# Rotary-embedding kernel: last tile split into a whole-row part and a part moved in half-row runs, with the unrotated halves copied from input to output in DRAM

A Trainium2 kernel in Tile, reviewed for correctness before it was run.

## The reference

~~~python
import numpy as np
def setup_inputs():
    batch, seq, heads, dim = (16, 512, 16, 64)
    return {'x': np.random.randn(batch, seq, heads, dim).astype(np.float32), 'cos': np.random.randn(seq, dim // 2).astype(np.float32), 'sin': np.random.randn(seq, dim // 2).astype(np.float32)}
def reference(x: np.ndarray, cos: np.ndarray, sin: np.ndarray) -> np.ndarray:
    batch, seq, heads, dim = x.shape
    half_dim = dim // 2
    x1, x2 = (x[..., :half_dim].copy(), x[..., half_dim:].copy())
    cos = cos[None, :, None, :].copy()
    sin = sin[None, :, None, :].copy()
    rotated_first = x1[..., :half_dim // 2] * cos[..., :half_dim // 2] - x1[..., half_dim // 2:] * sin[..., :half_dim // 2]
    rotated_second = x1[..., :half_dim // 2] * sin[..., :half_dim // 2] + x1[..., half_dim // 2:] * cos[..., :half_dim // 2]
    return np.concatenate([rotated_first, rotated_second, x2], axis=-1).astype(np.float32)
import numpy as _np_drawn
_drawn = setup_inputs
def setup_inputs():
    _np_drawn.random.seed(70126179)
    return _drawn()
~~~

## The kernel before

This version passed the check below.

~~~python
from contextlib import ExitStack
import concourse.bass as bass
import concourse.tile as tile
from concourse import bass_utils, mybir
from concourse._compat import with_exitstack
@with_exitstack
def kernel_body(
    ctx: ExitStack,
    tc: tile.TileContext,
    x: bass.AP,
    cos: bass.AP,
    sin: bass.AP,
    out: bass.AP,
):
    nc = tc.nc
    fp32 = mybir.dt.float32
    P = 128
    B, S, H, D = x.shape
    Q = D // 4
    HF = D // 2
    K = 16
    T = B * S // (P * K)
    PB = S // K
    REP = P // PB
    R = H * D
    NS = 3
    KC = K // 2
    KM = 13
    xf = x.rearrange("b s h d -> (b s h d)").rearrange("(t p f) -> t p f", t=T, p=P)
    of = out.rearrange("b s h d -> (b s h d)").rearrange("(t p f) -> t p f", t=T, p=P)
    cosf = cos.rearrange("(p k) j -> p (k j)", k=K)
    sinf = sin.rearrange("(p k) j -> p (k j)", k=K)
    const_pool = ctx.enter_context(tc.tile_pool(name="const", bufs=1))
    b_pool = ctx.enter_context(tc.tile_pool(name="bp", bufs=1, space=bass.MemoryType.PSUM))
    ring = const_pool.tile([P, NS, K, H, D], fp32)
    stage = const_pool.tile([P, 2, K, HF], fp32)
    spun = const_pool.tile([P, 2 * K, Q], fp32)
    packed = const_pool.tile([PB, 2 * K, Q], fp32)
    table = const_pool.tile([P, 2, K, 2, Q], fp32)
    def rows(t, lo, hi):
        return ring[:, t % NS, lo:hi].rearrange("p k h d -> p (k h d)")
    def load(t, lo=0, hi=K):
        return nc.sync.dma_start(out=rows(t, lo, hi), in_=xf[t, :, lo * R : hi * R])
    def store(t, lo=0, hi=K, queue=nc.sync):
        return queue.dma_start(out=of[t, :, lo * R : hi * R], in_=rows(t, lo, hi))
    nc.vector.memset(stage[:, :, :, 0:Q], 0.0)
    spread = stage.rearrange("(j b) t k i -> j b t (k i)", b=REP)
    nc.gpsimd.dma_start(out=spread[:, 0, 0], in_=cosf)
    nc.gpsimd.dma_start(out=spread[:, 0, 1], in_=sinf)
    load(0)
    load(1)
    load(2, 0, KC)
    PQ = PB // REP
    nc.vector.stream_shuffle(
        out=spun[:],
        in_=stage.rearrange("p t k j -> p (t k) j")[:, :, 0:Q],
        mask=[j % PQ * REP for j in range(PB)],
    )
    for q in reversed(range(REP)):
        n = PQ * (q + 1)
        nc.vector.tensor_copy(out=packed[0:n], in_=spun[q * PB : q * PB + n])
    for r in range(REP):
        nc.vector.tensor_copy(
            out=table[r * PB : (r + 1) * PB].rearrange("p t k c j -> p (t k) c j"),
            in_=packed.unsqueeze(2).to_broadcast((PB, 2 * K, 2, Q)),
        )
    C = table[:, 0].rearrange("p k c j -> p k (c j)")
    Sn = table[:, 1].rearrange("p k c j -> p k (c j)")
    def rotate(t, lo, hi):
        x1 = ring[:, t % NS, lo:hi, :, 0:HF]
        c = C[:, lo:hi].unsqueeze(2).to_broadcast((P, hi - lo, H, HF))
        s = Sn[:, lo:hi].unsqueeze(2).to_broadcast((P, hi - lo, H, HF))
        b_full = b_pool.tile([P, KC, H, HF], fp32, name="b_t")
        b_t = b_full[:, 0 : hi - lo]
        nc.vector.tensor_mul(out=b_t, in0=x1, in1=s)
        nc.vector.tensor_mul(out=x1, in0=x1, in1=c)
        nc.vector.tensor_sub(
            out=x1[:, :, :, 0:Q], in0=x1[:, :, :, 0:Q], in1=b_t[:, :, :, Q:HF]
        )
        return nc.vector.tensor_add(
            out=x1[:, :, :, Q:HF], in0=x1[:, :, :, Q:HF], in1=b_t[:, :, :, 0:Q]
        )
    rotate(0, 0, KC)
    rotate(0, KC, K)
    store(0)
    load(2, KC, K)
    load(3)
    rotate(1, 0, KC)
    rotate(1, KC, K)
    behind_loads = store(1)
    rotate(2, 0, KC)
    near = rotate(2, KC, KM)
    rotate(2, KM, K)
    store(2, queue=nc.gpsimd)
    tc.add_manual_dep(
        behind_loads.ins,
        near.ins.name,
        mybir.DependencyInfo(mybir.DependencyClass.Sync, mybir.DependencyReason.DATA),
        reason="the store follows the loads at the DMA engines",
    )
    rotate(3, 0, KC)
    rotate(3, KC, K)
    store(3)
_INS = ['x', 'cos', 'sin']
_OUTS = [((16, 512, 16, 64), 'float32')]
def kernel(**inputs):
    import numpy as _np
    import concourse.bacc as _bacc
    import concourse.tile as _tile
    from concourse import mybir as _mybir
    from concourse.bass_utils import run_bass_kernel_spmd as _run
    nc = _bacc.Bacc("TRN2", target_bir_lowering=False, num_devices=1)
    arrays, args = {}, []
    for name in _INS:
        a = _np.ascontiguousarray(inputs[name])
        if a.dtype.kind in "iu":
            a = a.astype(_np.int64)
        arrays[f"in_{name}_dram"] = a
        args.append(nc.dram_tensor(f"in_{name}_dram", a.shape, _mybir.dt.from_np(a.dtype), kind="ExternalInput").ap())
    for i, (shape, dtype) in enumerate(_OUTS):
        dt = _mybir.dt.from_np(_np.dtype(dtype))
        args.append(nc.dram_tensor(f"out_{i}_dram", shape, dt, kind="ExternalOutput").ap())
    with _tile.TileContext(nc) as tc:
        kernel_body(tc, *args)
    r = _run(nc, [arrays], core_ids=[0])
    got = tuple(r.results[0][f"out_{i}_dram"] for i in range(len(_OUTS)))
    return got[0]
~~~

## The change

The change shortens the tail of the kernel by moving less of the last tile through SBUF. Rows 0 to 10 of tile 3 are loaded, rotated and stored whole as before. For rows 10 to 16 only the first half of each head enters SBUF, is rotated and is stored, while the untouched second half is copied straight from `x` to `out`. Manual edges hold these 128-byte transfers until the large store of tile 3 is done, so that they have the DMA engines to themselves.

~~~diff
--- before.py
+++ after.py
@@ -42,8 +42,14 @@
     def load(t, lo=0, hi=K):
         return nc.sync.dma_start(out=rows(t, lo, hi), in_=xf[t, :, lo * R : hi * R])
     def store(t, lo=0, hi=K, queue=nc.sync):
         return queue.dma_start(out=of[t, :, lo * R : hi * R], in_=rows(t, lo, hi))
+    split = "t p (k h c d) -> t p k h c d"
+    xs = xf.rearrange(split, k=K, h=H, c=2)
+    os_ = of.rearrange(split, k=K, h=H, c=2)
+    ring_s = ring.rearrange("p n k h (c d) -> p n k h c d", c=2)
+    KS = 10
+    parts = [(KS, 13), (13, K)]
     nc.vector.memset(stage[:, :, :, 0:Q], 0.0)
     spread = stage.rearrange("(j b) t k i -> j b t (k i)", b=REP)
     nc.gpsimd.dma_start(out=spread[:, 0, 0], in_=cosf)
     nc.gpsimd.dma_start(out=spread[:, 0, 1], in_=sinf)
@@ -83,9 +89,9 @@
     rotate(0, 0, KC)
     rotate(0, KC, K)
     store(0)
     load(2, KC, K)
-    load(3)
+    load(3, 0, KS)
     rotate(1, 0, KC)
     rotate(1, KC, K)
     behind_loads = store(1)
     rotate(2, 0, KC)
@@ -98,10 +104,32 @@
         mybir.DependencyInfo(mybir.DependencyClass.Sync, mybir.DependencyReason.DATA),
         reason="the store follows the loads at the DMA engines",
     )
     rotate(3, 0, KC)
-    rotate(3, KC, K)
-    store(3)
+    rotate(3, KC, KS)
+    whole = store(3, 0, KS)
+    for lo, hi in parts:
+        short = nc.gpsimd.dma_start(
+            out=ring_s[:, 3 % NS, lo:hi, :, 0], in_=xs[3, :, lo:hi, :, 0]
+        )
+        tc.add_manual_dep(
+            short.ins,
+            whole.ins.name,
+            mybir.DependencyInfo(mybir.DependencyClass.Sync, mybir.DependencyReason.DATA),
+            reason="the short runs have the DMA engines to themselves",
+        )
+    for lo, hi in parts:
+        straight = nc.gpsimd.dma_start(out=os_[3, :, lo:hi, :, 1], in_=xs[3, :, lo:hi, :, 1])
+        tc.add_manual_dep(
+            straight.ins,
+            whole.ins.name,
+            mybir.DependencyInfo(mybir.DependencyClass.Sync, mybir.DependencyReason.DATA),
+            reason="the short runs have the DMA engines to themselves",
+        )
+    for lo, hi in parts:
+        rotate(3, lo, hi)
+    for lo, hi in parts:
+        nc.gpsimd.dma_start(out=os_[3, :, lo:hi, :, 0], in_=ring_s[:, 3 % NS, lo:hi, :, 0])
 _INS = ['x', 'cos', 'sin']
 _OUTS = [((16, 512, 16, 64), 'float32')]
 def kernel(**inputs):
     import numpy as _np
~~~

## The check

The check is the build for the chip, then a run in the instruction-level simulator with its race detector on. The run must end, and the outputs must be finite and agree with the reference within bounds. The ways it can end:

A. it passes
B. a data race: two accesses to the same memory (SBUF, PSUM or DRAM) that nothing orders, a PSUM bank conflict among them
C. a semaphore race: a wait that different increments can meet, or an increment or clear that is not ordered with a wait and can change what the wait sees
D. deadlock or hang: instructions wait on each other for ever, whether the build finds the cycle, the simulator stops, or the run times out
E. NaN or inf turns up in an output or on the way
F. wrong values: finite, but they differ from the reference by more than the check allows
G. a read of memory that was never written or still holds another tile's data, or an access out of bounds
H. the build refuses the kernel: no space, an operand or instruction that the hardware rules do not allow, or a check of the builder such as low-precision accumulation
I. the chip stops the program with an error

## The review, before the run

**Shapes and views.** `xf` is [4, 128, 16384]. `split` with k=16, h=16, c=2 leaves d=32, which equals HF. `xs[3, :, lo:hi, :, 0]` and `ring_s[:, 0, lo:hi, :, 0]` are both [128, 3, 16, 32]. The k step of 1024 is 16 × 64, so k and h fold into one dimension of 48. The last dimension is contiguous on both sides. `rotate(3, lo, hi)` addresses `ring[:, 0, lo:hi, :, 0:HF]`, exactly the bytes that the short loads write.

**Output coverage of tile 3.** `store(3, 0, KS)` writes rows 0–9 whole. The `straight` copies write c=1 of rows 10–12 and 13–15. The last loop writes c=0 of the same rows. Every element is written once, and no two writes share a byte. The reference passes `x2` through unchanged, so copying it from `x` is right.

**Uninitialised or stale reads.** After the change, c=1 of rows 10–15 in slot 0 still holds tile 0. Nothing reads it: `whole` stops at row 10, `rotate` touches only `0:HF`, and the final stores take c=0. Rows 8–9 come from `load(3, 0, KS)`, so `rotate(3, KC, KS)` reads loaded data.

**Ring slot 0 reuse.** Earlier users of rows 10–15 are `load(0)`, `rotate(0, ...)` and `store(0)`. The short loads overlap `store(0)`'s read and get that dependency. They also wait on `whole`, which waits on tile 3's rotates, on `load(3, 0, KS)` and so on `store(0)`. Each later rotate reads what its short load wrote, and each final store reads what its rotate wrote; both are tracked through `ring`. Final store (10, 13) may overlap rotate (13, 16), but the row ranges are disjoint.

**Direction of the manual edges.** The old edge, `behind_loads.ins` with `near.ins.name`, makes the store wait for the later rotate; only that reading fits its reason string. The new ones therefore make `short` and `straight` wait for `whole`, which was traced earlier. Even the opposite direction has no cycle: `whole` would wait for transfers that need only `store(0)` or nothing.

**Deadlock.** Sync carries three loads, `store(0)`, two loads, `store(1)` and `whole`. `store(1)` waits for `near`, whose input `load(2, KC, K)` is ahead of it. The GpSimd queue carries the tables, `store(2)`, two short, two straight and two final DMAs, each waiting only on earlier work. `b_t` has one slot, but its rotates run in code order on VectorE, and no release depends on a later tile.

**Semaphores.** SWDGE transfers go from 3 to 9. If eight completion lanes are used in turn, the ninth reuses the lane of the `cos` load. That load's waiter, the shuffle, precedes the table and every rotate, hence the last store. HWDGE transfers stay at 8.

**Descriptors.** Each new DMA has 128 × 48 = 6144 runs of 128 bytes, 384 per engine over 16 engines. The Trainium skill's page on debugging hangs warns of too many descriptors for the Pool queue's 16 KiB-per-partition carveout. Sixteen partitions of 16-byte descriptors hold 16384 per direction, so one DMA fits. Several queued together exceed that and rely on ring space being recycled.

**Space.** No tile is added: SBUF stays at 192 + 4 + 2 + 2 + 4 = 204 KiB, and `b_t` still fills PSUM's 16 KiB.

**Numerics.** The arithmetic is the same fp32 sequence in smaller row groups.

**Least trust.** The GpSimd transfers of 128-byte runs deserve the least, above all the DRAM-to-DRAM `straight` copies. Their writes to `out` interleave with those of the final stores, and no data dependency orders the two sets. That is safe if overlap is judged by bytes: c=0 and c=1 alternate every 128 bytes and never meet. A coarse interval test, or a builder limit on such patterns, is the remaining risk.

A 81%, B 6%, C 1%, D 3%, E 0.5%, F 1.5%, G 1%, H 5%, I 1%.

Forecast: A

## The result

The version passed the check. It also gave the right result on a Trainium2 chip.

## Which parts matter

Each of these was run through the same check:

- the change without its part at lines 87 to 87 (from `load(3)`) of the kernel before: passed the check
- the change without its part at lines 102 to 103 (from `rotate(3, KC, K)`) of the kernel before: gave wrong values ("output 0 (16, 512, 16, 64): relative error 6.148e-01 (under 2e-2 is asked for); farthest at (14, 218, 2, 3): 43.543304443359375 for -1.0315872430801392")

## Why

**Rows 10 to 15 of tile 3 get fresh data before they are rotated.** Tile 3 uses ring slot 3 % 3 = 0, which held tile 0. `load(3, 0, KS)` refreshes only rows 0 to 9. Rows 10 to 15 are refreshed by `out=ring_s[:, 3 % NS, lo:hi, :, 0], in_=xs[3, :, lo:hi, :, 0]`, over (10, 13) and (13, 16). `rotate(3, lo, hi)` reads `ring[:, t % NS, lo:hi, :, 0:HF]`, the same bytes, so the tracked read-after-write dependency orders it after the short load.

The second run shows what this is worth. Without the part at lines 102 to 103, the old `rotate(3, KC, K)` and `store(3)` return while the narrowed load stays. The farthest element is (14, 218, 2, 3). Its flat row is 14 × 512 + 218 = 7386, which is 6144 + 1242, so it lies in tile 3. 1242 = 77 × 16 + 10 gives partition 77, row 10, the first row that the narrow load leaves out.

That row still held tile 0's result and was rotated a second time. The size agrees. Six of 64 row groups are wrong, and normal `cos` and `sin` give a mean squared error of about 6 there, against a mean square of 1.5 in the reference. sqrt(6/64 × 6/1.5) is about 0.61, beside the reported 6.148e-01, if that figure is a ratio of norms.

**The narrow load is not needed for the right values.** The first run kept the full `load(3)` and passed. The short loads then rewrite the first halves with the same numbers from `x`. The narrow load saves traffic, but it makes the short loads the only source of those halves.

**The stale second halves never leave the ring.** In slot 0, c=1 of rows 10 to 15 still holds tile 0. `store(3, 0, KS)` stops before row 10, the final stores take `ring_s[:, 3 % NS, lo:hi, :, 0]`, and `rotate` stops at `HF`. Had a final store taken whole rows, tile 0's `x2` would have reached tile 3's output (not run).

**The output is written once.** `whole` covers rows 0 to 9. `straight` covers c=1 of rows 10 to 15, and the final stores cover c=0 of the same rows. Starting `parts` at 11 would leave row 10 out of all of them (not run).

**Slot reuse.** `store(0)` reads all 16 rows of slot 0. The short loads overwrite part of them and get a tracked dependency on that read. By the review's reading, the manual edges also put them behind `whole`. The edges concern timing, since `whole` touches rows 0 to 9 and the others rows 10 to 15.

**Not settled.** No run left out the manual edges alone (the run without the part at lines 102 to 103 dropped them together with the short transfers), so their direction and effect are open. No timing is shown. The room in the Pool descriptor rings for the queued transfers was not measured; the right result on the chip only shows no harm from it in that run.

## On a chip

A chip run did give the right result, but it is one result. The simulator pass leaves open how neighbouring 128-byte writes to `out` behave: `straight` and the final stores interleave at that pitch and share no byte, so no data dependency requires an order between them, and the Trainium skill's page "DMA: Bandwidth & Descriptors" says that transfers below 512 B are done as read-modify-write. That page does not say whether neighbouring bytes are rewritten, so the risk is neither shown nor excluded.

## The review in hindsight

The forecast was right. The deciding step was the stale-data paragraph: "After the change, c=1 of rows 10–15 in slot 0 still holds tile 0. Nothing reads it". It named the leftover bytes and then checked every later reader of slot 0 against them: `whole`, `rotate` and the final stores. The run without the part at lines 102 to 103 shows the danger of leftover data in these rows. Its farthest error falls on row 10 of tile 3 at index 3, which is in the first half; for that half the deciding step is the shapes paragraph's "exactly the bytes that the short loads write".

The coverage paragraph was the other necessary half. It accounted for each half-row of the output exactly once, from the bounds 10, 13 and 16.

One gap is real. The review gave least trust to the interleaved writes to `out` and called them safe on one condition: "That is safe if overlap is judged by bytes". That condition, like the remaining risk it names, concerns the race detector and the builder. For the chip it assumes that a short write leaves its neighbours alone, and the review did not weigh the read-modify-write below 512 B that the DMA page mentions. No run shows harm from it.

## What to carry to other kernels

When a load into a hand-managed ring slot is narrowed, list every later reader of the slot and show that each byte it reads was refreshed. A slot inside one large tile keeps the earlier trip's finite data: the run above that read such data reported wrong values, not a refused read. When one store is split into several, count each output element's writers from the slice bounds. Decode the farthest error's index into tile, partition and row; here it pointed at the first row left out.
